# A change to a kernel

A Trainium2 kernel in raw Bass. Each change is traced through the code before it is run; then its result is given, and at the end why.

## The inputs

From the reference program:

~~~python
D_MODEL = 1024
BATCH = 1
SEQ = 512
DEPTH = 1
DEC_BATCH = 1
DEC_SEQ = 32
PAST_LEN = 512
CHUNK = 64
N_HEADS = 16
Q_LORA = 256
KV_LORA = 128
NOPE_DIM = 64
ROPE_DIM = 32
V_DIM = 64
QK_DIM = NOPE_DIM + ROPE_DIM
ROPE_THETA = 10000.0
Q_BLOCK = 128
LRU_WIDTH = D_MODEL
LRU_BLOCKS = 8
LRU_BLOCK_W = LRU_WIDTH // LRU_BLOCKS
LRU_CONV_W = 4
RG_C = 8.0
D_FF = 2816
FFN_CONV_W = 3
EPS = 1e-6
N_IN = Q_LORA + KV_LORA + ROPE_DIM + LRU_WIDTH + 2 * D_MODEL
IN_SPLITS = (Q_LORA,
             Q_LORA + KV_LORA,
             Q_LORA + KV_LORA + ROPE_DIM,
             Q_LORA + KV_LORA + ROPE_DIM + LRU_WIDTH,
             Q_LORA + KV_LORA + ROPE_DIM + LRU_WIDTH + D_MODEL)
kernel_name = 'hybrid_mla_rglru_convffn_stream_step'
~~~

The reference program's inputs, by name, type and shape:

~~~text
x_prompt: float32 [1, 512, 1024]
x_sample: float32 [1, 32, 1024]
cache_kv_latent: float32 [1, 1, 512, 128]
cache_k_rope: float32 [1, 1, 512, 32]
state_lru_h: float32 [1, 1, 1024]
state_lru_conv: float32 [1, 1, 3, 1024]
state_ffn_conv: float32 [1, 1, 2, 5632]
g_mix_norm: float32 [1, 1024]
w_in: float32 [1, 1024, 3488]
g_q_a: float32 [1, 256]
w_q_b: float32 [1, 256, 1536]
g_kv_a: float32 [1, 128]
w_kv_b: float32 [1, 128, 2048]
g_qn: float32 [1, 64]
g_qr: float32 [1, 32]
g_kn: float32 [1, 64]
g_kr: float32 [1, 32]
lru_conv_w: float32 [1, 4, 1024]
lru_conv_b: float32 [1, 1024]
w_rg: float32 [1, 8, 128, 128]
b_rg: float32 [1, 1024]
w_ig: float32 [1, 8, 128, 128]
b_ig: float32 [1, 1024]
lru_lambda: float32 [1, 1024]
w_out: float32 [1, 1024, 1024]
g_ffn_norm: float32 [1, 1024]
w_up: float32 [1, 1024, 5632]
ffn_conv_w: float32 [1, 3, 5632]
ffn_conv_b: float32 [1, 5632]
w_down: float32 [1, 2816, 1024]
~~~

## The kernel

This version passes the check below. Parts that the changes do not touch are left out, as marked.

~~~python
import numpy as np
import concourse.bass as bass
from concourse import mybir
from concourse.alu_op_type import AluOpType as ALU
F32 = mybir.dt.float32
F32R = mybir.dt.float32r
I32 = mybir.dt.int32
ACT = mybir.ActivationFunctionType
X = mybir.AxisListType.X
P = 128
D = 1024
KD = D // P
SEQ, DEC, PAST = 512, 32, 512
CHUNK = 64
NH, NOPE, ROPE, VD = 16, 64, 32, 64
QK = NOPE + ROPE
HR = ROPE // 2
# ... lines 18 to 21 left out
LAT = QL + KVL + ROPE
# ... lines 23 to 26 left out
S0 = SEQ
T = S0 + DEC
# ... lines 29 to 34 left out
NK = SEQ + PAST + DEC
NKT = NK // P + 1
LASTP = P - DEC
NT = SEQ // P
TOK = [(i * P, 0, P) for i in range(NT)] + [(S0, LASTP, DEC)]
NTT = len(TOK)
# ... lines 41 to 47 left out
COLUMNS = {"U": LAT, "A": LAT + D, "B": LAT + 2 * D}
I_LAT, I_IN = 0, 4
I_G = I_IN + NF
I_OUT = I_G + 12
# ... lines 52 to 67 left out
        self.sem, self.n, self.term = sem, 0, 0
    def on(self, instruction, by=1):
# ... lines 70 to 88 left out
def layer(nc, i, c, o):
    from contextlib import ExitStack
    ctx = ExitStack()
    with ctx:
# ... lines 93 to 103 left out
        ident = fixed("ident", [P, P])
# ... lines 105 to 114 left out
        rsT = fixed("rsT", [P, T])
# ... lines 116 to 148 left out
        Pn = fixed("Pn", [P, 3, SEQ])
        PT = fixed("PT", [P, 2, SEQ])
# ... lines 151 to 160 left out
        ths = [a2[:, 3, :] if th_at[s] is None else at(f"th{s}", [P, TU], th_at[s]) for s in range(6)]
        lruw = at("lruw", [P, 4, 2, P], v_at)
        tmps = [at("tmp0", [P, TU], v_at + 4 * 2 * P * 4), at("tmp1", [P, TU], p_at + 3 * TB)]
        assert region + D * 4 + 4 * P * 4 + NTT * P * 4 <= region + KD * (LEAD + TU) * 4
        xnat = at("xnat", [P, NTT, D], zone)
        junk = at("junk", [P, D], region)
        junk2 = at("junk2", [P, NTT, QL], zone)
        vrows = at("vrows", [P, 4, P], region + D * 4)
        dgx = at("dgx", [P, NTT, P], region + D * 4 + 4 * P * 4)
# ... lines 170 to 175 left out
        lw_lo = at("lw_lo", [P, 4, 2 * LAT], gates_at + 2 * KD * P * 4, F32R)
        assert v_at + 4 * 2 * P * 4 + 4 * 2 * LAT * 4 <= att_end - NTT * 2 * HR * 4 and v_at + 4 * 2 * P * 4 >= zone + NTT * D * 4
# ... lines 178 to 205 left out
        PS = ctx.enter_context(nc.psum_tensor("PS", [P, 8, 512], F32))
# ... lines 207 to 210 left out
        def gate(kind, m):
            return gates[:, m % 3, "AB".index(kind), :]
# ... lines 213 to 221 left out
            return joined(2 * (g % 2))
        def up_pair(r):
            return PS[:, 2 * r:2 * r + 2, 0:HT]
        def halves(ap):
# ... lines 226 to 232 stand in the diff
        def x_tile(x, t, k0, k1):
            c0, _, n = TOK[t]
            return x[:, k0:k1, c0:c0 + n]
        def sem(name):
            return ctx.enter_context(nc.semaphore(name))
        s_ident, s_const, s_rows, s_state = sem("ident_in"), sem("const_in"), sem("rows_in"), sem("past_in")
        s_gain = sem("mix_gain_in")
        s_xt = [sem(f"x{t}_in") for t in range(NTT)]
        s_w = [sem(f"w{s}_in") for s in range(4)]
        s_lw = [sem(f"lruw{s}_in") for s in range(4)]
        s_wkq = [sem(f"pair_wkq{s}_in") for s in range(2)]
        s_wv = [sem(f"pair_wv{s}_in") for s in range(2)]
        s_out, s_lout = sem("stored"), sem("latents_stored")
        s_yout, s_ylast = [sem(f"y{s}_stored") for s in range(2)], sem("last_y_stored")
        s_hi, s_lo, s_used = sem("w_hi_done"), sem("w_lo_done"), sem("w_item_multiplied")
# ... lines 248 to 250 left out
        s_xTd, s_xTa = sem("x_transposed"), sem("xT_ready")
        s_xg, s_xgh, s_xgl = sem("x_scaled"), sem("x_tile_hi"), sem("x_tile_lo")
        s_ss, s_ms, s_rsg = sem("sums_of_squares"), sem("mean_squares"), sem("rsqrt_guess")
        s_rsn, s_rsb, s_rs = sem("x_rms_inverse"), sem("x_rms_spread"), sem("x_rms_ready")
        s_mask, s_mask1, s_cpre = sem("masks_in"), sem("second_masks_in"), sem("cleared_first")
        s_xh, s_xl = sem("x_hi"), sem("x_lo")
# ... lines 257 to 290 left out
        R2 = 2 * DEC
        TILES = (4, 4, 1, 2, 2, 1)
        def width(n):
            return (n % 4 + 1) * P if n < 8 else HP + DEC
        SP0 = 2 * P + R2
        fold = bc[:, 0:R2]
        def one(t, n, *rest):
            return t[(slice(None), bass.ds(n, 1)) + rest] if not isinstance(n, int) else t[(slice(None), slice(n, n + 1)) + rest]
        @block.sync
# ... lines 300 to 314 stand in the diff
            latent_weights(3)
            for v0, name, n in ((V_CB, "lru_conv_b", 8), (V_BR, "b_rg", 8), (V_BI, "b_ig", 8),
                                (V_LAM, "lru_lambda", 8), (V_H0, "state_lru_h", 8), (V_GFF, "g_ffn_norm", 8), (V_GQA, "g_q_a", NQ)):
                src = i[name][0] if name == "state_lru_h" else i[name]
                sp.dma_start(vrows[v0:v0 + n, 0, :], src.rearrange("a (m p) -> (a m) p", p=P)).then_inc(s_rows, 16)
# ... lines 320 to 326 left out
            def w_in_item(t):
                kind, n = FIRST[t - I_IN] if t < I_G else gate_of(t)
                sp.wait_ge(s_lo, t - 3)
                c0 = COLUMNS[kind] + n * P
                sp.dma_start(raw3[:, t % 4], w_in_k[:, :, c0:c0 + P]).then_inc(s_w[t % 4], 16)
            def w_out_item(t):
                c0 = (t - I_OUT) * P
                sp.wait_ge(s_lo, t - 3)
                sp.dma_start(raw3[:, t % 4], w_out_k[:, :, c0:c0 + P]).then_inc(s_w[t % 4], 16)
# ... lines 336 to 347 left out
            for t in range(I_IN, I_IN + 11):
# ... lines 349 to 356 left out
            for s in range(2):
                sp.dma_start(KT[QK:QK + NT, s, :], c["kmask"]).then_inc(s_mask, 16)
            for t in range(I_IN + 11, I_IN + 16):
# ... lines 360 to 362 left out
            for s in range(2):
                sp.dma_start(QT[QK:QK + NT, s, :], c["qmask"]).then_inc(s_mask, 16)
            key_query_weights(2)
            for t in range(I_IN + 16, I_G + 5):
                w_in_item(t)
            sp.wait_ge(s_bt, 6)
            for s in range(2, 4):
                sp.dma_start(KT[NOPE:QK, s, :], KT[NOPE:QK, 0, :]).then_inc(s_rope4, 16)
                sp.dma_start(KT[QK:QK + NT, s, :], c["kmask"]).then_inc(s_mask1, 16)
            sp.wait_ge(s_bt, KD)
            for s in range(2, 4):
                sp.dma_start(QT[QK:QK + NT, s, :], c["qmask"]).then_inc(s_mask1, 16)
# ... lines 375 to 388 left out
            with sp.Fori(0, NU // 4) as it:
                for r in range(4):
                    sp.wait_ge(s_lo, it * 4 + (I_UP + r - 3))
                    sp.dma_start(raw3[:, r], w_up_k[:, :, bass.ds(it * (2 * P) + ((r // 2) * P + (r % 2) * FF), P)]).then_inc(s_w[r], 16)
            with sp.Fori(0, 2) as it:
                for r in range(12):
                    m, k0 = r // 3, KD * (r % 3)
                    nk = min(KD, KF - k0)
                    sp.wait_ge(s_lo, it * 12 + (I_DOWN + r - 3))
                    sp.dma_start(raw3[:, r % 4, 0:nk], w_down_k[:, k0:k0 + nk, bass.ds(it * (4 * P) + m * P, P)]).then_inc(s_w[r % 4], 16)
# ... lines 399 to 401 left out
            sp.dma_start(y_p[:, :, m * P:(m + 1) * P], ynat[:, m % 2, 0:NT, :]).then_inc(s_ylast, 16)
            sp.dma_start(o[1][0][:, m * P:(m + 1) * P], ynat[0:DEC, m % 2, NT, :]).then_inc(s_ylast, 16)
            m = KD - 1
            for part in range(2):
                sp.wait_ge(s_yn, 2 * m + 1 + part)
                sp.dma_start(y_p[:, 2 * part:2 * part + 2, m * P:(m + 1) * P], ynat[:, m % 2, 2 * part:2 * part + 2, :]).then_inc(s_ylast, 16)
            sp.wait_ge(s_ylast, 16 * 5)
        @block.gpsimd
        def _(pool):
            step = Count(s_pool)
            pool.wait_ge(s_xt[NT], 16)
            pool.dma_start(bc[:, 0:KVL], i["g_kv_a"].broadcast_to([P, KVL])).then_inc(s_const, 16)
            pool.dma_start(bc[:, KVL + NOPE:KVL + QK], i["g_qr"].broadcast_to([P, ROPE])).then_inc(s_const, 16)
            pool.dma_start(bc[:, KVL + QK:], i["g_kr"].broadcast_to([P, ROPE])).then_inc(s_const, 16)
            for h in range(2):
                pool.dma_start(gkn[h * NOPE:(h + 1) * NOPE, :], i["g_kn"].rearrange("a p -> p a")).then_inc(s_const, 16)
                pool.dma_start(gqn[h * NOPE:(h + 1) * NOPE, :], i["g_qn"].rearrange("a p -> p a")).then_inc(s_const, 16)
            pool.dma_start(rope_in[:, :, :, :], c["rope"].rearrange("p (t c n) -> p t c n", t=NTT, c=2)).then_inc(s_const, 16)
# ... lines 420 to 427 left out
            def store_latents():
                pool.wait_ge(s_const, 16 * 8)
                pool.wait_ge(s_nn, NTT)
                k1, k2 = nat[:, :, LAT - ROPE:LAT - HR], nat[:, :, LAT - HR:LAT]
                for n, (a, b) in enumerate(((k1, cos), (k2, sin), (k1, sin), (k2, cos))):
                    step.on(nc.gpsimd.tensor_tensor(krot[:, n, :, :], a, b, ALU.mult))
                pool.wait_ge(s_pool, step.value())
                nc.gpsimd.tensor_tensor(k1, krot[:, 0, :, :], krot[:, 1, :, :], ALU.subtract).then_inc(s_krr, 1)
                nc.gpsimd.tensor_tensor(k2, krot[:, 2, :, :], krot[:, 3, :, :], ALU.add).then_inc(s_krr, 1)
                pool.wait_ge(s_krr, 2)
                for c0, n, dst_p, dst_s in ((QL, KVL, o[2], o[7]), (QL + KVL, ROPE, o[3], o[8])):
                    pool.dma_start(dst_p[0, 0].rearrange("(t p) n -> p t n", p=P), nat[:, 0:NT, c0:c0 + n]).then_inc(s_lout, 16)
                    pool.dma_start(dst_s[0, 0], nat[LASTP:P, NT, c0:c0 + n]).then_inc(s_lout, 16)
# ... lines 441 to 449 left out
            def sample_fold():
                pool.wait_ge(s_nn, NTT)
                nc.gpsimd.tensor_tensor(fold, ident[:, 0:R2], ident[:, R2:], ALU.add).then_inc(s_fold, 1)
# ... lines 453 to 512 left out
            with pool.Fori(0, NU // 4) as it:
                for j in range(2):
# ... lines 515 to 517 left out
                    nc.gpsimd.tensor_tensor(h_j[:, 0:SEQ], uct[:, j, 0:SEQ], h_j[:, 0:SEQ], ALU.mult)
                    nc.gpsimd.tensor_tensor(h_j[:, S0:], uct[:, j, US:], uct[:, 2 + j, US:], ALU.mult).then_inc(s_h2, 1)
# ... lines 520 to 533 left out
            for m in range(KD - 2):
                pool.wait_ge(s_yn, 2 * m + 2)
                pool.dma_start(y_p[:, :, m * P:(m + 1) * P], ynat[:, m % 2, 0:NT, :]).then_inc(s_yout[m % 2], 16)
                pool.dma_start(o[1][0][:, m * P:(m + 1) * P], ynat[0:DEC, m % 2, NT, :]).then_inc(s_yout[m % 2], 16)
# ... lines 538 to 541 left out
        def _(act):
# ... lines 543 to 545 left out
            def split_hi(t, slot, loaded, n=KD * P):
                act.wait_ge(s_w[slot % 4], loaded)
                if not isinstance(t, int) or t >= I_IN + 2:
                    act.wait_ge(s_used, t - 1)
                nc.scalar.activation(hi[:, slot % 2, 0:n], raw[:, slot % 4, 0:n], ACT.Copy).then_inc(s_hi, 1)
            def output_split_hi(r):
                t = I_OUT + r
                act.wait_ge(s_w[t % 4], 16 * (t // 4 + 1))
                nc.scalar.activation(out_hi[r - 2][:, :], raw[:, t % 4, :], ACT.Copy).then_inc(s_hi, 1)
            def rsqrt_guess(dst, src, sem_):
                link(nc.scalar.activation(dst, src, ACT.Ln))
                nc.scalar.activation(dst, dst, ACT.Exp, scale=-0.5).then_inc(sem_, 1)
            def x_hi(part):
                t, k0, k1 = XPARTS[part]
# ... lines 560 to 566 stand in the diff
                nc.scalar.activation(lw_hi[:, q, :], raw[:, q, 0:2 * LAT], ACT.Copy).then_inc(s_hi, 1)
            def squares(t):
                _, p0, _ = TOK[t]
                if t:
                    act.wait_ge(s_ss, t)
                nc.scalar.activation(junk[p0:, :], xnat[p0:, t, :], ACT.Square, accum_out=small[p0:, 2, t:t + 1]).then_inc(s_ss, 1)
            act.wait_ge(s_vecT, 1)
            nc.scalar.activation(vec[:, 0:8], PS[:, 2, 0:8], ACT.Copy).then_inc(s_vec, 1)
# ... lines 575 to 602 stand in the diff
                    act.wait_ge(s_latp, t + 1)
                else:
                    act.wait_ge(s_used, I_IN)
# ... lines 606 to 612 stand in the diff
                if n >= 6:
                    act.wait_ge(s_rec, n - 5)
                link(nc.scalar.activation(u_n[:, LEAD + US - 3:LEAD + US], vec[:, V_CS:V_CS + 24].rearrange("p (j m) -> p m j", j=3)[:, n, :],
                                          ACT.Copy))
                nc.scalar.activation(uc(n), u_n[:, 1:1 + TU], ACT.Identity, scale=vec[:, V_CW + n:V_CW + n + 1],
# ... lines 618 to 648 left out
            def latent_columns(t):
                c0, _, n = TOK[t]
                act.wait_ge(s_lt, t + 3)
                bank = PS[:, 4 + t, :]
                for a in range(NQ):
                    nc.scalar.activation(cqT[:, a, c0:c0 + n], bank[:, a * P:a * P + n], ACT.Copy, scale=vec[:, V_GQA + a:V_GQA + a + 1])
                nc.scalar.activation(latT[:, c0:c0 + n], bank[:, 2 * P:2 * P + n], ACT.Copy)
                nc.scalar.activation(KT[NOPE:QK, 0, c0:c0 + n], bank[NOPE:QK, 3 * P:3 * P + n], ACT.Copy).then_inc(s_lta, 1)
# ... lines 657 to 669 left out
            def split_item(t):
                split_hi(t, t, loaded(t))
# ... lines 672 to 697 left out
            def evacuate_v(q, u, bank):
# ... lines 699 to 701 left out
                tiles, p0 = (4, 0) if u < 2 else (1, LASTP)
                dst = V[p0:, q % 2, 4 * u:4 * u + tiles, 0:3:2, :]
                nc.scalar.activation(dst, PS[p0:, bank, 0:tiles * P].rearrange("p (t h n) -> p t h n", h=2, n=VD), ACT.Copy).then_inc(s_vf, 1)
# ... lines 705 to 715 left out
            def exps(p, n):
# ... lines 717 to 723 left out
                else:
                    nc.scalar.activation(Pn[:, 2, 0:HP], bank[:, 0:HP], ACT.Exp, bias=sm[:, 2:3])
                    nc.scalar.activation(Pn[0:R2, 2, HP:HP + DEC], bank[0:R2, HP:HP + DEC], ACT.Exp, bias=sm[0:R2, 2:3]).then_inc(s_e, 1)
# ... lines 727 to 735 left out
            def head_sums(p, h):
# ... lines 737 to 739 left out
                nc.scalar.activation(sums[rows(h), 0:SEQ], values_bank(h)[rows(1 - h), :], ACT.Copy).then_inc(s_sum, 1)
# ... lines 741 to 851 left out
            split_item(I_IN + 12)
# ... lines 853 to 863 left out
            for m in range(KD):
# ... lines 865 to 869 left out
                if m < 2 or m >= 4:
                    split_hi(t, t, loaded(t))
                nc.scalar.activation(sq2[:, m % 2, :], xT[:, m, :], ACT.Square).then_inc(s_x2q, 1)
            split_hi(I_UP + 2, 2, loaded(I_UP + 2))
            act.wait_ge(s_ms, 1)
            rsqrt_guess(rsT[:, :], nrm[:, 0, :], s_rsg)
            act.wait_ge(s_stT, 1)
            nc.scalar.activation(stT[0:64, :], PS[0:64, 7, 0:P], ACT.Copy).then_inc(s_stc, 1)
            def up_block(it, b):
                for r in range(4):
                    if b or r > 1:
                        split_hi(it * 4 + (I_UP + 4 * b + r + 2), r + 2, it * 16 + 16 * (10 + b + (r + 2) // 4))
                    elif r == 0:
                        split_hi(I_UP + 3, 3, loaded(I_UP + 3))
# ... lines 884 to 891 left out
            def y_natural(m, s):
                act.wait_ge(s_yt, m + 1)
                act.wait_ge(s_yout[s], 32 * (m // 2))
                nc.scalar.activation(ynat[:, s, 0:NT, :], PS[:, 4 + 2 * s, :].rearrange("p (a b) -> p a b", a=NT), ACT.Copy).then_inc(s_yn, 1)
                nc.scalar.activation(ynat[0:DEC, s, NT, :], PS[0:DEC, 5 + 2 * s, 0:P], ACT.Copy).then_inc(s_yn, 1)
            for m in range(KD):
                for q in range(3):
                    t = I_DOWN + 3 * m + q + 2
                    if t < N_ITEMS:
                        split_hi(t, t, 16 * (t // 4 + 1), min(KD, KF - KD * ((t - I_DOWN) % 3)) * P)
# ... lines 902 to 909 left out
            for part in range(2):
                act.wait_ge(s_yt, last + 1 + part)
                nc.scalar.activation(ynat[:, s, 2 * part:2 * part + 2, :], PS[:, (6, 0)[part], 0:2 * P].rearrange("p (a b) -> p a b", a=2), ACT.Copy).then_inc(s_yn, 1)
            act.wait_ge(s_ysample, 1)
            act.dma_start(o[1][0][:, last * P:(last + 1) * P], ynat[0:DEC, s, NT, :]).then_inc(s_ylast, 16)
        @block.vector
        def _(dve):
# ... lines 917 to 920 left out
            def split_lo(t, slot, n=KD * P):
                dve.wait_ge(s_hi, t + 1)
                tt(lo[:, slot % 2, 0:n], raw[:, slot % 4, 0:n], hi[:, slot % 2, 0:n].bitcast(F32), ALU.subtract).then_inc(s_lo, 1)
            def output_split_lo(r):
                dve.wait_ge(s_hi, I_OUT + r + 1)
                tt(out_lo[r - 2][:, :], raw[:, (I_OUT + r) % 4, :], out_hi[r - 2][:, :].bitcast(F32), ALU.subtract).then_inc(s_lo, 1)
# ... lines 927 to 930 left out
            def rsqrt(y, v, t):
                link(ts(y.bitcast(I32), v.bitcast(I32), -0.5, float(0x5F3759DF), ALU.mult, ALU.add))
                for _ in range(3):
# ... lines 934 to 936 left out
            nc.vector.memset(small[0:LASTP, 2, NT:NTT], 1.0).then_inc(s_cpre, 1)
            def x_scaled(part):
                t, k0, k1 = XPARTS[part]
                n = TOK[t][2]
                dve.wait_ge(s_xTd, part + 1)
                gain = vec[:, V_GMIX + k0:V_GMIX + k1].unsqueeze(2).to_broadcast([P, k1 - k0, n])
                tt(xg[:, t % 2, k0:k1, 0:n], x_columns(t, k0, k1), gain, ALU.mult).then_inc(s_xg, 1)
            def x_lo(part):
                t, k0, k1 = XPARTS[part]
                dve.wait_ge(s_xgh, part + 1)
                tt(x_tile(xnl, t, k0, k1), xg[:, t % 2, k0:k1, 0:TOK[t][2]], x_tile(xnh, t, k0, k1).bitcast(F32),
                   ALU.subtract).then_inc(s_xgl, 1)
            def latent_split_lo(q):
                dve.wait_ge(s_hi, q + 1)
# ... lines 951 to 970 stand in the diff
            rsqrt(small[:, 3, 0:NTT], small[:, 2, 0:NTT], small[:, 3, 8:8 + NTT])
# ... lines 972 to 981 stand in the diff
            link(nc.vector.reciprocal(q, la_s[:, :]))
            link(tt(e, la_s[:, :], q, ALU.min))
            link(ts(q, e, 2.0, None, ALU.add))
            link(nc.vector.reciprocal(q2, q))
# ... lines 986 to 988 left out
            for d in (15, 13, 11, 9, 7, 5, 3, 1):
                link(tt(acc, acc, q2, ALU.mult))
                link(ts(acc, acc, 1.0 / d, None, ALU.add))
            link(tt(acc, acc, q, ALU.mult))
# ... lines 993 to 998 stand in the diff
            def latent_norms():
                dve.wait_ge(s_const, 16 * 8)
                ts(bc[:, KVL + NOPE:KVL + QK], bc[:, KVL + NOPE:KVL + QK], SCALE, None, ALU.mult).then_inc(s_gqr, 1)
                link(stt(gkn[:, :], gkn[:, :], SCALE, gqn[:, :], ALU.mult, ALU.mult))
# ... lines 1003 to 1032 left out
            def past_columns():
                dve.wait_ge(s_lt, 1)
                nc.vector.tensor_copy(latT[:, SEQ:SEQ + PAST], PS[:, 4, :]).then_inc(s_lte, 1)
                dve.wait_ge(s_lt, 2)
                nc.vector.tensor_copy(KT[NOPE:QK, 0, SEQ:SEQ + PAST], PS[NOPE:QK, 5, :]).then_inc(s_lte, 1)
            def latent_columns(t):
                c0, _, n = TOK[t]
                dve.wait_ge(s_lt, t + 3)
                bank = PS[:, 4 + t if t < NT else 0, :]
                for a in range(NQ):
                    ts(cqT[:, a, c0:c0 + n], bank[:, a * P:a * P + n], vec[:, V_GQA + a:V_GQA + a + 1], None, ALU.mult)
                k0 = c0 if t < NT else SEQ + PAST
                nc.vector.tensor_copy(latT[:, k0:k0 + n], bank[:, 2 * P:2 * P + n])
                nc.vector.tensor_copy(KT[NOPE:QK, 0, k0:k0 + n], bank[NOPE:QK, 3 * P:3 * P + n]).then_inc(s_lte, 1)
# ... lines 1047 to 1071 left out
            def columns(q, v, bank):
                par, bank = q % 2, PS[:, bank, :]
                dve.wait_ge(s_tr, q * 5 + (v + 1))
                if v < 3:
                    k0, c0, n = (v * 512, 0, 512) if v < 2 else (SEQ + PAST, LASTP, DEC)
                    for h in range(2 if v == 2 else 1):
                        ins = ts(KT[0:NOPE, 2 * par + h, k0:k0 + n], bank[h * NOPE:(h + 1) * NOPE, c0:c0 + n],
                                 gkn[h * NOPE:(h + 1) * NOPE, :], None, ALU.mult)
                        if v == 2:
                            ins = nc.vector.tensor_copy(QT[0:QK, 2 * par + h, S0:], bank[0:QK, P + h * DEC:P + (h + 1) * DEC])
                else:
                    ins = nc.vector.tensor_copy(QT[0:QK, 2 * par + 1, 0:SEQ], bank[0:QK, :])
                ins.then_inc(s_trf, 1)
            def row_max(p, n):
# ... lines 1086 to 1089 left out
                else:
                    link(nc.vector.tensor_reduce(sm[:, 3:4], bank[:, 0:HP], X, ALU.max, negate=True))
                    nc.vector.tensor_reduce(sm[0:R2, 4:5], bank[0:R2, HP:HP + DEC], X, ALU.max, negate=True)
# ... lines 1093 to 1096 left out
            def split_item(t):
                split_lo(t, t)
            def gate_half(item, j):
# ... lines 1100 to 1107 left out
                tt(gate(kind, m)[:, cols], PS[:, j, 0:HT], rsT[:, cols], ALU.mult).then_inc(s_gf, 1)
            def gated_values(p, h):
                g_p = gate("A", p)[rows(h), 0:SEQ]
# ... lines 1111 to 1113 left out
            def gated_sample(p):
                dve.wait_ge(s_sv, p + 1)
                for h in range(2):
                    bank = PS[:, 6 + p % 2, SEQ - R2 + h * DEC:SEQ - R2 + (h + 1) * DEC]
                    g_p = gate("A", p)[rows(h), S0:]
                    stt(g_p, g_p, 1.0, bank[rows(h), :], ALU.add, ALU.mult)
                    last = nc.vector.tensor_copy(sums[rows(h), S0:], bank[rows(1 - h), :])
                last.then_inc(s_o, 1)
            def gated_recurrence(p):
# ... lines 1123 to 1125 left out
                stt(h_p[:, 0:SEQ], g_p[:, 0:SEQ], 1.0, h_p[:, 0:SEQ], ALU.add, ALU.mult)
                stt(h_p[:, S0:T], g_p[:, S0:], 1.0, h_p[:, US:], ALU.add, ALU.mult).then_inc(s_hb, 1)
# ... lines 1128 to 1137 left out
            def attend(p):
                kq, following = p + 2 < NP_, p + 1 < NP_
                gate_items = fills(p)
                for n in range(9):
# ... lines 1142 to 1170 left out
                    if n == 4:
# ... lines 1172 to 1177 left out
                        if 1 <= p <= 5:
                            split_item(17 + 2 * p)
                        if kq:
                            gate_half(gate_items[0], 1)
                    if n == 4 and p == 0:
                        split_item(I_IN + 13)
                    if n == 5 and following:
                        columns(p + 1, 2, 0)
                    if n == 7:
# ... lines 1187 to 1189 left out
                        if p < 7:
                            split_item(18 + 2 * p if p < 5 else 23 + p)
# ... lines 1192 to 1205 left out
            def evacuate_padded(dst, bank):
                tt(dst[:, 0:SEQ], joined(bank)[:, 0:SEQ], rsT[:, 0:SEQ], ALU.mult)
                tt(dst[:, US:TU], joined(bank)[:, S0:], rsT[:, S0:], ALU.mult).then_inc(s_free, 1)
            def evacuate_first(g):
                kind, n = FIRST[g]
                dve.wait_ge(s_used, I_IN + g + 1)
                if kind == "U":
                    evacuate_padded(U[:, n, LEAD:], 2 * (g % 2))
                else:
                    tt(gate(kind, n), pair(g), rsT[:, :], ALU.mult).then_inc(s_free, 1)
            dve.wait_ge(s_nat, NTT)
# ... lines 1217 to 1223 stand in the diff
                evacuate_first(g)
                if g == 0:
                    split_item(I_IN + 2)
                    for t in range(NTT):
# ... lines 1228 to 1241 left out
                if g:
                    split_item(I_IN + g + 2)
# ... lines 1244 to 1255 left out
            split_item(I_IN + 11)
# ... lines 1257 to 1282 left out
            split_item(I_IN + 12)
# ... lines 1284 to 1298 left out
            for m in range(KD):
# ... lines 1300 to 1305 left out
                if m < 2 or m >= 4:
                    split_lo(t, t)
            nc.vector.memset(upx[:, :, 0:LEAD], 0.0)
            nc.vector.memset(upx[:, :, LEAD + SEQ:LEAD + US], 0.0)
            dve.wait_ge(s_x2t, 1)
            ts(halves(nrm[:, 0, :]), PS[:, 4:6, 0:HT], 1.0 / D, EPS, ALU.mult, ALU.add).then_inc(s_ms, 1)
            split_lo(I_UP + 2, 2)
            dve.wait_ge(s_rsg, 1)
            newton(rsT[:, :], nrm[:, 0, :], nrm[:, 1, :])
            def up_block(it, b):
                carried = vec[:, F_S:F_S + 2 * NU].rearrange("p (s m) -> p m s", s=2)
                out_ = st2[:, :, :].rearrange("p (a b) m -> p m a b", a=2)
                for r in range(4):
# ... lines 1319 to 1324 left out
                    if b or r > 1:
                        split_lo(it * 4 + (I_UP + 4 * b + r + 2), r + 2)
                    elif r == 0:
                        split_lo(I_UP + 3, 3)
# ... lines 1329 to 1343 left out
            for m in range(KD):
                for q in range(3):
                    t = I_DOWN + 3 * m + q + 2
                    if t < N_ITEMS:
                        split_lo(t, t, min(KD, KF - KD * ((t - I_DOWN) % 3)) * P)
# ... lines 1349 to 1361 left out
            nc.vector.tensor_copy(ynat[0:DEC, s, NT, :], PS[0:DEC, 1, 0:P]).then_inc(s_ysample, 1)
        @block.tensor
        def _(pe):
            mm = nc.tensor.matmul
            def product(x_h, x_l, rank, items, ready=None, midway=None, at_k=KD - 1):
                total = items[-1][2] + items[-1][3]
                for t, slot, k0, nk in items:
                    pe.wait_ge(s_lo, t + 1)
                    for k in range(nk):
                        if midway is not None and k == at_k:
                            midway()
                        if ready is not None:
                            pe.wait_ge(ready[0], ready[1] + k0 + k + 1)
                        cols = slice(k * P, (k + 1) * P)
                        for w, x, first in ((hi, x_h, True), (hi, x_l, False), (lo, x_h, False)):
                            for j in range(2):
# ... lines 1378 to 1393 stand in the diff
                for a, (c0, n) in enumerate(((0, V_N), (V_N, 2 * NU), (V_N + 2 * NU, 2 * NU), (V_N + 4 * NU, 2 * NU))):
                    last = nc.tensor.transpose(PS[:, 2, c0:c0 + n], vrows[0:n, a, :], ident[0:n, 0:n])
# ... lines 1396 to 1410 stand in the diff
                    last.then_inc(s_used, 1)
                elif q == 3:
                    last.then_inc(s_latp, 1)
            def x_rms_spread():
                pe.wait_ge(s_rsn, 1)
                for t, (c0, p0, n) in enumerate(TOK):
                    dst = PS[:, 0, c0:c0 + n] if t < NT else PS[:, 1, 0:n]
                    last = mm(dst, ones[:, :], dgx[:, t, p0:p0 + n], start=True, stop=True)
                last.then_inc(s_rsb, 1)
# ... lines 1420 to 1439 stand in the diff
            for t in range(4):
                latent_product(t, 3)
            latent_product(4, 0)
            latent_product(4, 1)
            x_rms_spread()
            latent_product(4, 2)
            latent_product(4, 3)
# ... lines 1447 to 1450 left out
            def lru(n):
# ... lines 1452 to 1455 left out
                for a in range(2):
                    for j in range(2):
                        last = mm(PS[:, 4 + 2 * a + j, 0:HU], lruw[:, n % 4, a, :], uc(n)[:, j * HU:(j + 1) * HU], start=True, stop=True)
                last.then_inc(s_lru, 1)
            def past_transposes():
                pe.wait_ge(s_state, 32)
                pe.wait_ge(s_nat, 3)
                for t in range(PAST // P):
                    last = nc.tensor.transpose(PS[:, 4, t * P:(t + 1) * P], past[:, t, 0:P], ident[:, :])
                last.then_inc(s_lt, 1)
                for t in range(PAST // P):
                    last = nc.tensor.transpose(PS[0:QK, 5, t * P:(t + 1) * P], past[:, t, KVL + ROPE - QK:], ident[:, :])
                last.then_inc(s_lt, 1)
            def latent_transposes(t):
                _, p0, n = TOK[t]
                idn = ident[p0:, p0:]
                bank = PS[:, 4 + t if t < NT else 0, :]
                for a in range(3):
                    nc.tensor.transpose(bank[:, a * P:a * P + n], nat[p0:, t, a * P:(a + 1) * P], idn)
                nc.tensor.transpose(bank[0:QK, 3 * P:3 * P + n], nat[p0:, t, LAT - QK:LAT], idn).then_inc(s_lt, 1)
            def keys_queries(q, u, bank):
# ... lines 1477 to 1479 left out
                for a in range(TILES[u]):
                    if u < 3:
                        t = 4 * u + a
                        k0 = t * P if t < NKT - 1 else NK - P
                        last = mm(bank[:, a * P:(a + 1) * P], latT[:, k0:k0 + P], wkv[:, q % 2, 0, :], start=True, stop=True)
                    else:
                        c0, p0, n = TOK[2 * (u - 3) + a]
                        for k in range(NQ):
                            last = mm(bank[:, a * 2 * QK:(a + 1) * 2 * QK], cqT[:, k, c0 - p0:c0 - p0 + P], wq[:, q % 2, k, :],
                                      start=(k == 0), stop=(k == NQ - 1))
                last.then_inc(s_kq, 1)
            def transpose_kq(q, v, bank):
# ... lines 1492 to 1496 left out
                if v < 2:
                    for a in range(4):
                        last = nc.tensor.transpose(bank[:, a * P:(a + 1) * P],
                                                   Kn[par][:, 4 * v + a, :, :].rearrange("p h n -> p (h n)"), ident[:, :])
                elif v == 2:
                    nc.tensor.transpose(bank[:, 0:P], Kn[par][:, NKT - 1, :, :].rearrange("p h n -> p (h n)"), ident[:, :])
                    for h in range(2):
                        last = nc.tensor.transpose(bank[0:QK, P + h * DEC:P + (h + 1) * DEC], Qn[par][LASTP:, NT, h, :],
                                                   ident[LASTP:, LASTP:])
                else:
                    for a in range(4):
                        last = nc.tensor.transpose(bank[0:QK, a * P:(a + 1) * P], Qn[par][:, a, v - 3, :], ident[:, :])
                last.then_inc(s_tr, 1)
            def values_in(q, u, bank):
                if u == 0:
                    pe.wait_ge(s_wv[q % 2], 32 * (q // 2) + 32)
                for a in range(TILES[u]):
                    t = 4 * u + a
                    k0 = t * P if t < NKT - 1 else NK - P
                    last = mm(PS[:, bank, a * P:(a + 1) * P], latT[:, k0:k0 + P], wkv[:, q % 2, 1, :], start=True, stop=True)
                last.then_inc(s_v, 1)
            def gate_half(item, j):
                pe.wait_ge(s_lo, item + 1)
                for k in range(KD):
                    cols = slice(k * P, (k + 1) * P)
                    for w, x, first in ((hi, xnh, True), (hi, xnl, False), (lo, xnh, False)):
                        last = mm(PS[:, j, 0:HT], w[:, item % 2, cols], x[:, k, j * HT:(j + 1) * HT],
                                  start=(k == 0 and first), stop=(k == KD - 1 and w is lo))
                last.then_inc(s_used if j else s_gp, 1)
            def scores(p, n):
# ... lines 1527 to 1536 left out
                if n < 8:
                    w = width(n)
                    mm(bank[:, 0:w], QT[0:QK + NT, 2 * par + h, t * P:(t + 1) * P], KT[0:QK + NT, 2 * par + h, 0:w],
                       start=True, stop=True).then_inc(s_s, 1)
                else:
                    for h in range(2):
                        q_s, k_s = QT[0:QK, 2 * par + h, S0:], KT[0:QK, 2 * par + h, :]
                        r0, r1 = slice(h * DEC, (h + 1) * DEC), slice((2 + h) * DEC, (3 + h) * DEC)
                        mm(bank[r0, 0:HP], q_s, k_s[:, SEQ:SEQ + HP], start=True, stop=True)
                        mm(bank[r1, 0:HP], q_s, k_s[:, SEQ + HP:SEQ + PAST], start=True, stop=True)
                        last = mm(bank[r0, HP:HP + DEC], q_s, k_s[:, SEQ + PAST:], start=True, stop=True)
                    last.then_inc(s_s, 1)
            def transpose_probs(p, n):
# ... lines 1550 to 1555 left out
                for a in range(n % 4 + 1 if n < 8 else 2):
                    last = nc.tensor.transpose(bank[:, a * P:(a + 1) * P], Pn[:, n % 3, a * P:(a + 1) * P], ident[:, :])
# ... lines 1558 to 1560 left out
            def values(p, n):
# ... lines 1562 to 1575 left out
                else:
                    for a in range(3):
                        for g in range(4 if a < 2 else 2):
                            tile, h = 4 + a + 2 * (g // 2) if a < 2 else NKT - 1, g % 2
                            c0 = a * P + g * DEC
# ... lines 1581 to 1584 left out
            def sample_values(p):
# ... lines 1586 to 1589 left out
                mm(PS[:, 6 + b, SEQ - R2:SEQ], PT[:, b, SP0:SP0 + P], fold, start=True, stop=True).then_inc(s_sv, 1)
            def output_product(r, k0, nk):
                w_hi, w_lo = (out_hi[r - 2], out_lo[r - 2]) if r in (2, 3) else (hi[:, r % 2, :], lo[:, r % 2, :])
                for k in range(k0, k0 + nk):
                    pe.wait_ge(s_ml, k + 1)
                    cols = slice(k * P, (k + 1) * P)
                    for w, x, first in ((w_hi, mxh, True), (w_hi, mxl, False), (w_lo, mxh, False)):
                        for j in range(2):
                            last = mm(PS[:, 2 * (r % 4) + j, 0:HT], w[:, cols], x[:, k, j * HT:(j + 1) * HT],
                                      start=(k == 0 and first), stop=(k == KD - 1 and w is w_lo))
                return last
            def attend(p):
# ... lines 1602 to 1604 left out
                for n in range(9):
# ... lines 1606 to 1621 left out
                    if p == NP_ - 1 and 1 <= n <= EARLY:
                        if n == 1:
                            pe.wait_ge(s_vf, 3 * NP_)
                            pe.wait_ge(s_trf, 4 * NP_)
                            pe.wait_ge(s_lo, I_OUT + 1)
# ... lines 1627 to 1682 left out
            pe.wait_ge(s_rs, 1)
            pe.wait_ge(s_vec, 2)
            for g, (kind, n) in enumerate(FIRST):
# ... lines 1686 to 1691 left out
                product(xnh, xnl, g % 2, [(I_IN + g, I_IN + g, 0, KD)], None, early_keys(g), 5)
                if g == 0:
                    past_transposes()
                if g == 2:
# ... lines 1696 to 1699 left out
                    for t in range(NT):
                        latent_transposes(t)
                if g == 3:
                    pe.wait_ge(s_free, 3)
                    latent_transposes(NT)
# ... lines 1705 to 1711 left out
            for u in (4, 5):
                keys_queries(1, u, u - 4)
            for v in range(4):
                pe.wait_ge(s_kqf, 7 + v)
                transpose_kq(0, v, 4 + v)
# ... lines 1717 to 1728 stand in the diff
                attend(p)
            for r in range(3):
                if r == 1:
                    pe.wait_ge(s_e, 9 * NP_)
                if r:
                    pe.wait_ge(s_o, 3 * NP_ - 3 + r)
                    pe.wait_ge(s_sum, 2 * NP_ - 2 + r)
                pe.wait_ge(s_lo, I_OUT + r + 1)
# ... lines 1737 to 1741 left out
            for r in range(3, KD):
# ... lines 1743 to 1746 left out
                pe.wait_ge(s_lo, I_OUT + r + 1)
                output_product(r, 0, KD).then_inc(s_used, 1)
            def x2_sums():
                pe.wait_ge(s_ss2, KD)
                nc.tensor.transpose(PS[0:64, 7, 0:P], st[:, :, :].rearrange("p a b -> p (a b)"), ident[:, :]).then_inc(s_stT, 1)
                for j in range(2):
                    last = mm(PS[:, 4 + j, 0:HT], ones[:, :], x2ss[:, j * HT:(j + 1) * HT], start=True, stop=True)
# ... lines 1754 to 1765 left out
            def y_transpose(m):
# ... lines 1767 to 1772 left out
                for t, (c0, _, n) in enumerate(TOK):
                    dst = PS[0:n, 4 + 2 * s, t * P:(t + 1) * P] if t < NT else PS[0:n, 5 + 2 * s, 0:P]
                    last = nc.tensor.transpose(dst, yT[:, s, c0:c0 + n], ident[:, :])
                last.then_inc(s_yt, 1)
            def last_product(m):
                x_parts = ((hi, hh), (hi, hl), (lo, hh))
                for j, q in ((None, 0), (None, 1), (0, 2), (1, 2)):
                    k0, slot = KD * q, (3 * m + q) % 2
                    pe.wait_ge(s_lo, I_DOWN + 3 * m + q + 1)
                    for k in range(k0, min(k0 + KD, KF)):
                        cols = slice((k - k0) * P, (k - k0 + 1) * P)
                        for n, (w, x) in enumerate(x_parts):
                            for jj in (0, 1) if j is None else (j,):
                                last = mm(PS[:, 2 * (m % 2) + jj, 0:HT], w[:, slot, cols], x[:, k, jj * HT:(jj + 1) * HT],
# ... lines 1787 to 1790 left out
            def last_y(m):
                s = m % 2
                pe.wait_ge(s_yn, 2 * m - 2)
                for part in range(2):
                    pe.wait_ge(s_free, G_DOWN + m + 1 + part)
                    for t, (c0, _, n) in list(enumerate(TOK))[2 * part:2 + 3 * part]:
                        dst = PS[0:n, (6, 0)[part], t % 2 * P:(t % 2 + 1) * P] if t < NT else PS[0:n, 1, 0:P]
                        last = nc.tensor.transpose(dst, yT[:, s, c0:c0 + n], ident[:, :])
                    last.then_inc(s_yt, 1)
            for m in range(KD):
# ... lines 1801 to 1807 left out
                if m == 0:
                    pe.wait_ge(s_gc, NU)
                    pe.wait_ge(s_stc, 1)
                    for a in range(2):
                        last = nc.tensor.transpose(PS[0:2 * NU, 7, a * P:(a + 1) * P],
                                                   st2[:, 2 * a:2 * a + 2, :].rearrange("p a b -> p (a b)"), ident[:, :])
# ... lines 1814 to 1816 left out
_INS = ["x_prompt", "x_sample", "cache_kv_latent", "cache_k_rope", "state_lru_h", "state_lru_conv", "state_ffn_conv",
# ... lines 1818 to 1820 left out
_OUTS = [(1, SEQ, D), (1, DEC, D),
         (1, 1, SEQ, KVL), (1, 1, SEQ, ROPE), (1, 1, D), (1, 1, 3, D), (1, 1, 2, 2 * FF),
         (1, 1, DEC, KVL), (1, 1, DEC, ROPE), (1, 1, D), (1, 1, 3, D), (1, 1, 2, 2 * FF)]
def constants():
    inv = (THETA ** (-np.arange(0, ROPE, 2, dtype=np.float32) / ROPE)).astype(np.float32)
    rope = np.zeros((P, NTT, 2 * HR), np.float32)
    for t in range(NTT):
        pos = (np.arange(P) + t * P if t < NT else np.maximum(np.arange(P) - LASTP, 0) + PAST).astype(np.float32)
        ang = pos[:, None] * inv[None, :]
        rope[:, t, 0:HR], rope[:, t, HR:] = np.cos(ang), np.sin(ang)
    kmask, qmask = np.zeros((NT, NK), np.float32), np.zeros((NT, T), np.float32)
    for t in range(NT):
        kmask[t, t * P + CHUNK:(t + 1) * P] = MASKED
        qmask[t, t * P:t * P + CHUNK] = 1.0
    return {"ident": np.eye(P, dtype=np.float32), "rope": rope.reshape(P, -1), "kmask": kmask, "qmask": qmask}
# ... lines 1836 to 1854 left out
~~~

## The check

Each version is built for the chip and then run in the instruction-level simulator with its race detector on. The run must end, and the outputs must be finite and agree with the reference within bounds. A version can fail by a data race, a semaphore race, a deadlock, NaN or inf, wrong values, a read of memory that it has not written, or a refusal by the build. The simulator fills memory that was never written with NaN and refuses most reads of bytes that still belong to an earlier tile.

## Change 1, to the kernel above

~~~diff
--- before.py
+++ after.py
@@ -226,7 +226,11 @@
             return ap.rearrange("p (a b) -> p a b", a=2)
         def score_bank(p, n):
             return PS[:, 2 + 2 * ((p + n) % 2), :]
-        XPARTS = [(0, 0, 4), (0, 4, 8)] + [(t, 0, 8) for t in range(1, NTT)]
+        XPARTS = [(0, 0, 4), (0, 4, 8), (1, 0, 4), (1, 4, 8)] + [(t, 0, 8) for t in range(2, NTT)]
+        def parts_of(t):
+            return sum(part[0] <= t for part in XPARTS)
+        def part_with(t, k):
+            return [k0 <= k < k1 and tile == t for tile, k0, k1 in XPARTS].index(True)
         def x_columns(t, k0, k1):
             bank = 6 if t in (1, 3) else 0
             return PS[:, bank:bank + 2, :].rearrange("p a (k n) -> p (a k) n", k=4)[:, k0:k1, 0:TOK[t][2]]
@@ -300,15 +304,19 @@
         def _(sp):
             sp.dma_start(ident[:, :], c["ident"]).then_inc(s_ident, 16)
             sp.dma_start(vrows[V_GMIX:V_GMIX + 8, 0, :], i["g_mix_norm"].rearrange("a (m p) -> (a m) p", p=P)).then_inc(s_gain, 16)
-            def load_x(t):
+            def load_x(t, d0=0, d1=D):
                 c0, p0, n = TOK[t]
-                src = i["x_prompt"][0, c0:c0 + n, :] if t < NT else i["x_sample"][0]
-                sp.dma_start(xnat[p0:, t, :], src).then_inc(s_xt[t], 16)
+                src = i["x_prompt"][0, c0:c0 + n, d0:d1] if t < NT else i["x_sample"][0]
+                sp.dma_start(xnat[p0:, t, d0:d1], src).then_inc(s_xt[t], 16)
             def latent_weights(t):
                 sp.dma_start(raw[:, t, 0:2 * LAT].rearrange("p (k n) -> p k n", k=2),
                              w_in_k[:, 2 * t:2 * t + 2, 0:LAT]).then_inc(s_w[t], 16)
-            for t in range(3):
-                load_x(t)
+            load_x(0, 0, D // 2)
+            latent_weights(0)
+            load_x(0, D // 2, D)
+            for t in range(1, 3):
+                load_x(t, 0, D // 2)
+                load_x(t, D // 2, D)
                 latent_weights(t)
             load_x(3)
             load_x(4)
@@ -560,7 +568,7 @@
                 act.wait_ge(s_xg, part + 1)
                 nc.scalar.activation(x_tile(xnh, t, k0, k1), xg[:, t % 2, k0:k1, 0:TOK[t][2]], ACT.Copy).then_inc(s_xgh, 1)
             def x_kept(t):
-                act.wait_ge(s_xTd, t + 2)
+                act.wait_ge(s_xTd, parts_of(t))
                 nc.scalar.activation(x_tile(xT, t, 0, KD), x_columns(t, 0, KD), ACT.Copy).then_inc(s_xTa, 1)
             def latent_split_hi(q):
                 act.wait_ge(s_w[q], 16)
@@ -575,28 +583,30 @@
             x_hi(0)
             latent_split_hi(0)
             x_hi(1)
+            x_hi(2)
+            latent_split_hi(1)
+            x_hi(3)
             x_kept(0)
-            latent_split_hi(1)
-            x_hi(2)
             x_kept(1)
+            x_hi(4)
+            latent_split_hi(2)
             act.wait_ge(s_cpre, 1)
             squares(0)
-            latent_split_hi(2)
-            x_hi(3)
             x_kept(2)
+            x_hi(5)
             squares(1)
-            x_hi(4)
             x_kept(3)
-            x_hi(5)
+            x_hi(6)
             x_kept(4)
             latent_split_hi(3)
             for t in range(2, NTT):
                 squares(t)
+            split_hi(I_IN, I_IN, 32)
+            split_hi(I_IN + 1, I_IN + 1, 32)
             act.wait_ge(s_vecT, 2)
             nc.scalar.activation(vec[:, 8:V_ALL], PS[:, 2, 8:V_ALL], ACT.Copy).then_inc(s_vec, 1)
             act.wait_ge(s_vec, 2)
             nc.scalar.activation(la_s[:, :], vec[:, V_LAM:V_LAM + KD], ACT.Exp, scale=-1.0).then_inc(s_spe, 1)
-            split_hi(I_IN, I_IN, 32)
             act.wait_ge(s_rsn, 1)
             for t in range(NTT):
                 if t < NT:
@@ -606,7 +616,6 @@
                 nc.scalar.activation(nat[:, t, :], PS[:, 3 + t, 0:LAT], ACT.Copy, scale=small[:, 3, t:t + 1])
                 nc.scalar.activation(junk2[:, t, :], PS[:, 3 + t, 0:QL], ACT.Square, scale=small[:, 3, t:t + 1],
                                      accum_out=small[:, 0, t:t + 1]).then_inc(s_nat, 1)
-            split_hi(I_IN + 1, I_IN + 1, 32)
             def first_tap(g, n):
                 u_n = U[:, n, :]
                 act.wait_ge(s_free, g + 1)
@@ -951,20 +960,22 @@
                 tt(lw_lo[:, q, :], raw[:, q, 0:2 * LAT], lw_hi[:, q, :].bitcast(F32), ALU.subtract).then_inc(s_lo, 1)
             dve.wait_ge(s_vec, 1)
             x_scaled(0)
-            x_scaled(1)
             x_lo(0)
             latent_split_lo(0)
+            x_scaled(1)
+            x_scaled(2)
             x_lo(1)
-            x_scaled(2)
+            x_lo(2)
             latent_split_lo(1)
-            x_lo(2)
             x_scaled(3)
-            latent_split_lo(2)
             x_lo(3)
             x_scaled(4)
+            x_lo(4)
+            latent_split_lo(2)
             x_scaled(5)
-            x_lo(4)
             x_lo(5)
+            x_scaled(6)
+            x_lo(6)
             latent_split_lo(3)
             dve.wait_ge(s_ss, NTT)
             link(ts(small[:, 2, 0:NTT], small[:, 2, 0:NTT], 1.0 / D, EPS, ALU.mult, ALU.add))
@@ -972,10 +983,8 @@
             for t in range(NTT):
                 last = ts(dgx[:, t, :], ident[:, :], small[:, 3, t:t + 1], None, ALU.mult)
             last.then_inc(s_rsn, 1)
-            dve.wait_ge(s_rsb, 1)
-            nc.vector.tensor_copy(rsT[:, 0:SEQ], PS[:, 0, :])
-            nc.vector.tensor_copy(rsT[:, S0:], PS[:, 1, 0:DEC]).then_inc(s_rs, 1)
             split_lo(I_IN, I_IN)
+            split_lo(I_IN + 1, I_IN + 1)
             dve.wait_ge(s_spe, 1)
             e, q, q2, acc, mxl_ = (small[:, 4 + n // 4, 8 * (n % 4):8 * (n % 4) + 8] for n in range(5))
             lam = vec[:, V_LAM:V_LAM + KD]
@@ -993,6 +1002,9 @@
             link(ts(mxl_, lam, -1.0, 0.0, ALU.mult, ALU.max))
             link(stt(acc, acc, 2.0, mxl_, ALU.mult, ALU.add))
             ts(la_s[:, :], acc, -8.0, None, ALU.mult).then_inc(s_sp, 1)
+            dve.wait_ge(s_rsb, 1)
+            nc.vector.tensor_copy(rsT[:, 0:SEQ], PS[:, 0, :])
+            nc.vector.tensor_copy(rsT[:, S0:], PS[:, 1, 0:DEC]).then_inc(s_rs, 1)
             nc.vector.memset(U[:, :, LEAD + SEQ:LEAD + US], 0.0)
             nc.vector.memset(U[:, :, 0:LEAD], 0.0).then_inc(s_dve, 1)
             step.n += 1
@@ -1217,7 +1229,6 @@
             link(tt(lsq[:, :, :], nat[:, :, QL:], nat[:, :, QL:], ALU.mult))
             nc.vector.tensor_reduce(small[:, 0, NTT:2 * NTT], lsq[:, :, 0:KVL], X, ALU.add)
             link(nc.vector.tensor_reduce(small[:, 0, 2 * NTT:3 * NTT], lsq[:, :, KVL:], X, ALU.add))
-            split_item(I_IN + 1)
             latent_norms()
             for g in range(9):
                 kind, n = FIRST[g]
@@ -1378,16 +1389,19 @@
                                 last = mm(joined_half(2 * rank, j), w[:, slot % 2, cols], x[:, k0 + k, j * HT:(j + 1) * HT],
                                           start=(k0 + k == 0 and first), stop=(k0 + k == total - 1 and w is lo))
                     last.then_inc(s_used, 1)
-            def x_transpose(t):
+            def x_transpose(part):
+                t, k0, k1 = XPARTS[part]
                 _, p0, n = TOK[t]
-                pe.wait_ge(s_xt[t], 16)
+                pe.wait_ge(s_xt[t], 32 if t < 3 and k1 == KD else 16)
                 if t >= 2:
-                    pe.wait_ge(s_xg, t)
+                    pe.wait_ge(s_xg, parts_of(t - 2))
                     pe.wait_ge(s_xTa, t - 1)
-                for k in range(KD):
+                for k in range(k0, k1):
                     last = nc.tensor.transpose(x_columns(t, k, k + 1)[:, 0], xnat[p0:, t, k * P:(k + 1) * P], ident[p0:, p0:])
-                    if k == KD - 1 or t == 0 and k == 3:
-                        last.then_inc(s_xTd, 1)
+                last.then_inc(s_xTd, 1)
+            def keep_clock(bank, count):
+                for _ in range(count):
+                    mm(PS[:, bank, 0:P], ident[:, :], ident[:, :], start=True, stop=True)
             def vectors_transpose():
                 pe.wait_ge(s_rows, 16 * 13)
                 pe.wait_ge(s_vec, 1)
@@ -1396,15 +1410,17 @@
                 last.then_inc(s_vecT, 1)
             def latent_product(t, q):
                 w0 = TOK[t][0] - TOK[t][1]
-                pe.wait_ge(s_lo, q + 1)
                 if t in (3, 4):
-                    pe.wait_ge(s_xg, 5)
+                    pe.wait_ge(s_xg, parts_of(3))
                     pe.wait_ge(s_xTa, 4)
                 for kk in range(2):
                     k = 2 * q + kk
-                    pe.wait_ge(s_xgl, (1 if k < 4 else 2) if t == 0 else t + 2)
+                    pe.wait_ge(s_xgl, part_with(t, k) + 1)
+                    pe.wait_ge(s_hi, q + 1)
                     cols = slice(kk * LAT, (kk + 1) * LAT)
                     for w, x in ((lw_hi, xnh), (lw_hi, xnl), (lw_lo, xnh)):
+                        if w is lw_lo:
+                            pe.wait_ge(s_lo, q + 1)
                         last = mm(PS[:, 3 + t, 0:LAT], x[:, k, w0:w0 + P], w[:, q, cols],
                                   start=(k == 0 and w is lw_hi and x is xnh), stop=(k == KD - 1 and w is lw_lo))
                 if t == NT:
@@ -1420,20 +1436,24 @@
             pe.wait_ge(s_ident, 16)
             pe.wait_ge(s_gain, 16)
             nc.tensor.transpose(PS[:, 2, 0:8], vrows[0:8, 0, :], ident[0:8, 0:8]).then_inc(s_vecT, 1)
+            keep_clock(5, 3)
             x_transpose(0)
+            keep_clock(5, 3)
             x_transpose(1)
             latent_product(0, 0)
+            x_transpose(2)
+            x_transpose(3)
+            keep_clock(5, 4)
+            latent_product(1, 0)
             latent_product(0, 1)
-            x_transpose(2)
-            latent_product(1, 0)
             latent_product(1, 1)
+            x_transpose(4)
             latent_product(0, 2)
             latent_product(1, 2)
-            x_transpose(3)
-            latent_product(2, 0)
-            latent_product(2, 1)
-            x_transpose(4)
-            latent_product(2, 2)
+            for q in range(3):
+                latent_product(2, q)
+            x_transpose(5)
+            x_transpose(6)
             for q in range(3):
                 latent_product(3, q)
             vectors_transpose()
@@ -1717,12 +1737,15 @@
             pe.wait_ge(s_free, NF)
             transpose_kq(0, 4, 3)
             for u in range(2):
+                keep_clock(2, 2)
                 pe.wait_ge(s_kqf, 11 + u)
                 values_in(0, u, u)
+            keep_clock(2, 4)
             pe.wait_ge(s_tra, 3)
             values_in(0, 2, 7)
             pe.wait_ge(s_rope4, 16)
             pe.wait_ge(s_mask, 16 * 4)
+            keep_clock(2, 2)
             scores(0, 0)
             scores(0, 1)
             for p in range(NP_):
~~~

### Trace

1. Hunks in order.
   - `XPARTS` grows from 6 to 7 entries, and `parts_of` and `part_with` are added.
   - `load_x` gets a column range. Tiles 0, 1 and 2 load as two DMAs each, both incrementing `s_xt[t]`. `latent_weights(0)` moves between the halves of tile 0.
   - `x_kept` waits on `parts_of(t)`.
   - ACT reorders `x_hi`, `x_kept`, `squares` and the latent splits, and takes items 4 and 5 earlier (`hi`, `s_hi`).
   - DVE reorders `x_scaled`, `x_lo` and the latent splits. It splits item 5 earlier and moves the `rsT` copies after the softplus (`s_rs`).
   - DVE drops the later `split_item(I_IN + 1)`.
   - PE: `x_transpose` takes a part. `keep_clock` writes bank 5 early and bank 2 late. `latent_product` waits by part and on `s_hi`, and the order changes.

2. Tables. `XPARTS` is (0,0,4), (0,4,8), (1,0,4), (1,4,8), (2,0,8), (3,0,8), (4,0,8). `parts_of` gives 2, 4, 5, 6, 7 for t = 0..4. `part_with(0,3)` is 0, `part_with(0,4)` is 1, `part_with(1,4)` is 3 and `part_with(4,0)` is 6. With one increment per part, `s_xTd`, `s_xg`, `s_xgh` and `s_xgl` each end at 7, so the tables are consistent.

3. Loads. For t=0, SP issues `load_x(0, 0, D // 2)`, the weights, then `load_x(0, D // 2, D)`. No SP wait stands between them. Each half ends in `.then_inc(s_xt[t], 16)`, so both are in flight on `s_xt[0]`. The consumer is `pe.wait_ge(s_xt[t], 32 if t < 3 and k1 == KD else 16)`. Part 0 has k1 = 4 and waits for 16; part 1 waits for 32.

4. Question: does 16 prove that the first half has landed? The Trainium skill's DMA page says that a DMA's 16 counts come from engines that finish independently. It also says that two in-flight DMAs sharing one semaphore can meet a threshold together before the first has landed, and that completion is not FIFO per issuing engine. Here 10 counts from columns 0:512 plus 6 from columns 512:1024 make 16. Nothing on PE covers the gap: before `x_transpose(0)` it has only `s_ident`, `s_gain` and that wait. `nc.tensor.transpose(... xnat[p0:, t, k * P:(k + 1) * P] ...)` with k = 0..3 can then read bytes still being written. The wait at 16 is met by different increments.

5. Tile 1 repeats it. SP issues `load_x(1, 0, 512)` and `load_x(1, 512, 1024)` back to back, and part 2 has k1 = 4 and waits for 16. Tile 2 has only part 4, k1 = 8, and waits for 32, the full total. Tiles 3 and 4 have one DMA and wait for 16, also the total. The printed waits on `s_const`, at 16 * 8 for its 3 + 4 + 1 loads, and on `s_mask`, at 16 * 4, take totals. The second masks have their own `s_mask1`, and the mix gain has `s_gain` apart from `s_rows`. The producers behind `s_rope4` at 16 are partly left out.

6. Does the front part deadlock? ACT does x_hi(0), split 0 and x_hi(1). The last needs `s_xg` 2, from DVE's x_scaled(0), x_lo(0), lo 0, x_scaled(1), which needs `s_xTd` 2. PE gives that before latent_product(0,0). That product needs `s_xgl` 1, `s_hi` 1 and `s_lo` 1, all reachable. PE then runs parts 2 and 3, giving `s_xTd` 4, with no back wait at t = 1. ACT x_hi(2), split 1 and x_hi(3) alternate with DVE x_scaled(2), x_lo(1), x_lo(2), lo 1, x_scaled(3), x_lo(3). No cycle there.

7. Part 4 waits for `s_xg` 2 and `s_xTa` 1. x_kept(0) follows x_hi(3), whose `s_xg` 4 is available by then. DVE's x_scaled(4) needs `s_xTd` 5, and x_hi(4) then needs `s_xg` 5. Part 5 needs `s_xg` 4 and `s_xTa` 2; part 6 needs `s_xg` 5 and `s_xTa` 3, from x_kept(2), which stands before x_hi(5). The chain closes without a cycle.

8. Do ACT and DVE read one PSUM bank together? x_kept(0) reads banks 0 and 1, and x_scaled(1) reads bank 1. x_kept(0) comes after x_hi(3), which waited `s_xg` 4, so the scaling of tiles 0 and 1 is over. x_kept(2) follows x_hi(4) with `s_xg` 5, x_kept(3) follows x_hi(5), and x_kept(4) follows x_hi(6). All are ordered. The halves of tile 0 lie in banks 0 and 1, so PE's part 1 avoids DVE's read of bank 0.

9. `xg[:, t % 2]` reuse: x_scaled(4) overwrites slot 0 after x_lo(1), which waited `s_xgh` 2, so ACT's reads of tile 0 are done. x_scaled(5) follows x_lo(3), and x_scaled(6) follows x_lo(4). These close.

10. `keep_clock(5, ...)` writes 128 columns of bank 5. Tiles 0 and 1 accumulate in banks 3 and 4, and the transposes use 0, 1, 6 and 7. Bank 5 belongs to latent_product(2, q), whose first matmul has `start` and is later in PE program order; the skill's PSUM page has matmul writes land in issue order. `ident` was awaited. `keep_clock(2, ...)` comes after `s_free` NF and the `s_kqf` waits up to 10, and before scores(0,0) uses bank 2 with `start=True`. Earlier users of bank 2 in the omitted lines cannot be checked fully.

11. Latent products for tiles 3 and 4 use banks 6 and 7. They wait `s_xg` 6 and `s_xTa` 4, so tile 3's readers are finished. The `s_hi` q+1 wait covers `lw_hi`, and `s_lo` q+1 is taken before the first use of `lw_lo`.

12. Items 4 and 5: `w_in_item(4)` needs `s_lo` 1 and `w_in_item(5)` needs `s_lo` 2, so the raw slots are free. `s_hi` becomes 5 then 6, and DVE's split_lo waits 5 then 6. The removed `split_item(I_IN + 1)` is replaced by the earlier split, so the count is kept. Whether `hi` or `lo` slot 1 shares bytes with a buffer still live there rests on omitted allocations.

13. `rsT` copies: PE's `x_rms_spread` needs only `s_rsn`, which DVE signals before the softplus. PE waits `s_rs` before its first input product reuses banks 0 and 1. `s_spe` depends on `s_vecT` 2, issued earlier on PE. No cycle.

14. Weighing: the reordered chain, PSUM sharing and slot reuse close where printed. The partial wait at 16 on `s_xt[0]`, and again on `s_xt[1]`, does not: two unordered DMA completions feed it. It is the first x wait PE meets. Its consequence would be a data race on `xnat`, but the fault itself is an ambiguous semaphore wait. The forecast is a semaphore race; the remaining doubt is whether the detector treats same-queue completions as ordered.

Verdict before the run: it fails with a semaphore race (chance of passing: 17 in 100).

### Result

The version failed with a semaphore race.

~~~text
SemaphoreRace: PE (I-3743) waits for semaphore $105 x0_in >= 16, which can be met by SP (I-138) (incremented it to 16) and also by SP (I-140) (incremented it to 32): on hardware the wait may pass after either.
~~~

## Trying a fix

Steps 4 and 5 found it: the message's PE wait on x0_in >= 16 is part 0's, and SP's I-138 and I-140, reaching 16 and 32, are tile 0's unordered halves. Tile 1 repeats the slip. Second halves need their own semaphores; waiting for 32 would discard the early start.

~~~diff
--- before.py
+++ after.py
@@ -243,4 +243,5 @@
         s_gain = sem("mix_gain_in")
         s_xt = [sem(f"x{t}_in") for t in range(NTT)]
+        s_xr = [sem(f"x{t}_rest_in") for t in range(3)]
         s_w = [sem(f"w{s}_in") for s in range(4)]
         s_lw = [sem(f"lruw{s}_in") for s in range(4)]
@@ -308,5 +309,5 @@
                 c0, p0, n = TOK[t]
                 src = i["x_prompt"][0, c0:c0 + n, d0:d1] if t < NT else i["x_sample"][0]
-                sp.dma_start(xnat[p0:, t, d0:d1], src).then_inc(s_xt[t], 16)
+                sp.dma_start(xnat[p0:, t, d0:d1], src).then_inc(s_xr[t] if d0 else s_xt[t], 16)
             def latent_weights(t):
                 sp.dma_start(raw[:, t, 0:2 * LAT].rearrange("p (k n) -> p k n", k=2),
@@ -1393,5 +1394,8 @@
                 t, k0, k1 = XPARTS[part]
                 _, p0, n = TOK[t]
-                pe.wait_ge(s_xt[t], 32 if t < 3 and k1 == KD else 16)
+                if k0 == 0:
+                    pe.wait_ge(s_xt[t], 16)
+                if t < 3 and k1 == KD:
+                    pe.wait_ge(s_xr[t], 16)
                 if t >= 2:
                     pe.wait_ge(s_xg, parts_of(t - 2))
~~~

Each x semaphore now has one DMA, so 16 means all its bytes landed. Parts 0 and 2 wait for the first half, parts 1 and 3 for the second, and part 4 for both; tiles 3 and 4 are unchanged. Three more semaphores are needed, whose total rests on left-out lines. The remaining risk is a hidden second fault, likely in buffers shared by the earlier item splits or in bank 2; the printed order closes. Chance of passing: 80 in 100.

The patched version passed the check.

The run confirms the cause for `x0_in`. The patch cures the fault: each half keeps its early start, and no part waits for more bytes than before, so nothing of the change is given up. Tile 1's new semaphore was not tested alone. Tile 2's own `s_xr[2]` was not required, since its wait for 32 was the full total. The patched version was not run on a chip.

## Why change 1 failed

The rule comes from the message: a wait must not be satisfiable by either of two increments that nothing orders. Before the split, one DMA per tile fed each `s_xt[t]`, so 16 was its total and could come from nowhere else.

A chip could be harmed too: the other half's engine completions can fill the count, so PE may transpose stale `xnat` columns (not run).

The trace in hindsight. Step 4 decided it: it set the wait for 16 against two unordered increments on `s_xt[0]`, and its 10 + 6 = 16 stands. Step 5 named the same fault for tile 1; the patched version does not have it, though the failing run stopped at tile 0. The result settles the doubt in step 14 about same-queue completions for this wait: the checker does not count the two halves' increments of `s_xt[0]` as ordered. Steps 10 and 12 left open bank 2's omitted users and omitted allocations; the patched version keeps those lines, which answers them for the check only.

To carry over. When a semaphore gets a second increment, as when one DMA load is split in two, check every wait below the new total: a count of 16 names the first half only if the second half's increment is ordered after the first half's or after the wait. Where it is ordered after neither, wait for the total, give each half its own semaphore, or add that order.
